# A change to a kernel

A Trainium2 kernel in raw Bass. Each change is traced through the code before it is run; then its result is given, and at the end why.

## The inputs

From the reference program:

~~~python
D_MODEL = 1024
BATCH = 1
SEQ = 256
DEPTH = 2
HEAD_DIM = 64
BLOCK_Q = 128
ROPE_THETA = 10000.0
LN_EPS = 1e-5
N_SB_HEADS = D_MODEL // (2 * HEAD_DIM)
N_DSA_HEADS = D_MODEL // (2 * HEAD_DIM)
N_IDX_HEADS = 4
IDX_DIM = 64
DSA_TOPK_MAX = 256
N_DIFF_HEADS = D_MODEL // (2 * HEAD_DIM)
DIFF_DIM = HEAD_DIM
D_FF = ((-(-8 * D_MODEL // 3)) + 255) // 256 * 256
SB_W = N_SB_HEADS * HEAD_DIM
DSA_W = N_DSA_HEADS * HEAD_DIM
EVEN_SPLITS = (SB_W, SB_W, SB_W, DSA_W, HEAD_DIM, HEAD_DIM, N_IDX_HEADS * IDX_DIM, IDX_DIM, N_IDX_HEADS)
EVEN_IN = sum(EVEN_SPLITS)
EVEN_OUT = SB_W + DSA_W
DIFF_W = N_DIFF_HEADS * 2 * DIFF_DIM
N_EVEN = (DEPTH + 1) // 2
N_ODD = DEPTH // 2
ALPHA = (2 * DEPTH) ** 0.25
BETA = (8 * DEPTH) ** -0.25
F32 = jnp.float32
DEPTH_2 = 1
N_META = 16
HGRN_HEADS = 8
HGRN_EXPAND = 128
HGRN_FDIM = HGRN_HEADS * HGRN_EXPAND
HGRN_VDIM = D_MODEL
HGRN_HEAD_V = HGRN_VDIM // HGRN_HEADS
CONV_DIM = D_MODEL
CONV_WIDTH = 3
D_FF_2 = 2816
FFN_CONV_WIDTH = 3
def setup_inputs(seed=0):
    out = dict(first_inputs(seed))
    for name, value in second_inputs(seed + 1).items():
        if name != "x":
            out[name + "_2"] = value
    return out
def setup_inputs(seed=0):
    import zlib
    import numpy as np
    out = dict(_drawn_inputs(seed))
    spreads = {}
    factors = {'lam_q1': 187.456,
     'lam_k1': 36.576,
     'lam_q2': 8.0,
     'lam_k2': 8.0,
     'subln_g': 8.0,
     'lb_param_2': 8.0,
     'attn_norm_w_2': 2.86,
     'hgrn_norm_w_2': 31.603,
     'ffn_norm_w_2': 13.736,
     'ffn_conv_b_2': 20.764,
     'final_norm_w_2': 21.499}
    for name, (base, spread) in spreads.items():
        noise = np.random.default_rng([zlib.crc32(name.encode()), seed]).standard_normal(out[name].shape)
        drawn = base * np.exp(spread * noise) if base else spread * noise
        out[name] = jnp.asarray(drawn.astype(out[name].dtype))
    for name, factor in factors.items():
        out[name] = (out[name] * factor).astype(out[name].dtype)
    return out
~~~

## The kernel

This version passes the check below. Parts that the changes do not touch are left out, as marked.

~~~python
import math
from contextlib import ExitStack
import numpy as np
import concourse.bass as bass
from concourse import mybir
F32 = mybir.dt.float32
F32R = mybir.dt.float32r
I32 = mybir.dt.int32
ALU = mybir.AluOpType
ACT = mybir.ActivationFunctionType
P = 128
D = 1024
KT = D // P
T1 = 256
META = 16
T2 = META + T1
FF = 2816
FT = FF // P
UNIT = 1024
RAW = 8
SPLIT = 4
LEAD = 3
DEPTH = 2
# ... lines 24 to 31 left out
LEVELS = (64, 32, 16, 8, 4, 2, 1)
ROUND = 1.5 * 2.0 ** 23
SEGMENTS = [
# ... lines 35 to 61 left out
START, SPLIT_UNITS = starts()
MOD_UNITS = SEGMENTS[0][1]
LATE_UNITS = 8
SECTIONS = 6 * DEPTH
SIDE = SECTIONS - 3
# ... lines 67 to 129 left out
def build(nc, weights, side_weights, xT, metaT, vecs, consts, positions, out):
    with ExitStack() as ctx:
        def sb(name, shape, dt=F32, on=ctx):
            return on.enter_context(nc.sbuf_tensor(name, shape, dt))
        def sem(name):
            return ctx.enter_context(nc.semaphore(name))
        raw = sb("raw", [P, RAW, UNIT])
        whi = sb("whi", [P, SPLIT, UNIT], F32R)
        wlo = sb("wlo", [P, SPLIT, UNIT], F32R)
        x = sb("x", [P, KT, T2])
        xa = sb("xa", [P, KT, T1])
        cst = sb("cst", [P, NCST])
        vec = sb("vec", [P, NVEC])
        mods = sb("mods", [P, 2 * 6 * KT])
        small = sb("small", [P, 96])
        affine = sb("affine", [P, 3, 4, KT])
# ... lines 146 to 154 stand in the diff
        meta_pairs = sb("meta_pairs", [META, HEADS, META])
        with ExitStack() as ffn:
            hhi = sb("hhi", [P, KT, T2], F32R, ffn)
            hlo = sb("hlo", [P, KT, T2], F32R, ffn)
            ahi = sb("ahi", [P, FT, T2], F32R, ffn)
            alo = sb("alo", [P, FT, T2], F32R, ffn)
        free_hhi = sb("free_hhi", [P, KT * T2])
        free_hlo = sb("free_hlo", [P, KT * T2])
# ... lines 163 to 180 stand in the diff
        def rec_tok(n):
            return side_conv[0:META, 0:D] if n == 0 else free_hhi[:, D * (n - 1):D * n]
        def state(n):
            return free_hlo[:, D * n:D * n + D]
# ... lines 185 to 188 left out
        load_done = [sem(f"load_done{n}") for n in range(RAW // 2)]
        acc_free = [sem(f"acc_free{n}") for n in range(4)]
        names = """hi_ready lo_ready units_done small_loaded cst_loaded x_loaded pos_loaded act_step dve_step pool_step
            csilu_ready first_used side_loaded0 side_loaded1 side_done side_used mods_done mods_ready affine_ready xa_ready x_norm h_f32 hhi_ready h_ready angles_ready trig_ready
            mean_ready d_ready sq_ready var_ready std_ready vt_mm vt_read rope_mm rope_done
# ... lines 194 to 200 left out
        S = {n: sem(n) for n in names}
        (hi_ready, lo_ready, units_done, small_loaded, cst_loaded, x_loaded, pos_loaded, act_step, dve_step, pool_step,
         csilu_ready, first_used, side_loaded0, side_loaded1, side_done, side_used, mods_done, mods_ready, affine_ready, xa_ready, x_norm, h_f32, hhi_ready, h_ready, angles_ready, trig_ready,
         mean_ready, d_ready, sq_ready, var_ready, std_ready, vt_mm, vt_read, rope_mm, rope_done,
# ... lines 205 to 218 left out
        def lin(i, m, per=8):
            return m if i is None else i * per + m
# ... lines 221 to 226 left out
            def wait(self, back=0):
                self.eng.wait_ge(self.s, lin(self.i, self.n - back, self.per))
        def each(eng, n, fn, head=0, tail=0, steps=None, per=0):
# ... lines 230 to 233 left out
            if rounds:
                first = steps.n if steps else 0
# ... lines 236 to 247 left out
        def unit_loaded(eng, i, m):
            c = (m + MOD_UNITS + (LATE_UNITS if m >= SEG["even"] else 0)) // RAW + 1
            eng.wait_ge(load_done[((m + MOD_UNITS) % RAW) // 2], lin(i, 16 * c, 16))
# ... lines 251 to 265 left out
        SEG = {name: n for name, n, _ in SEGMENTS}
# ... lines 267 to 270 left out
        def _(sp):
            sp.dma_start(vec[:, :], vecs).then_inc(small_loaded, 16)
            sp.dma_start(pos[:, :], positions.partition_broadcast(P)).then_inc(pos_loaded, 16)
            slots = RAW // 2
            def load(s, chunk):
                sp.dma_start(raw[:, 2 * s:2 * s + 2, :].rearrange("p a b -> p (a b)"), weights[chunk])\
                    .then_inc(load_done[s], 16)
# ... lines 278 to 283 left out
            for name, n, kind in SEGMENTS:
                first, split0, _ = START[name]
                chunks = min(n // 2, CHUNKS - slots - first // 2)
                def follow(i, j):
                    if kind == "mod":
                        sp.wait_ge(first_used, lin(i, (MOD_UNITS if name == "late" else 0) + 2 * j + 2))
                    else:
                        sp.wait_ge(lo_ready, lin(i, split0 + 2 * j + 2))
                    load((first // 2 + j) % slots, lin(i, first // 2 + j + slots, slots))
# ... lines 293 to 306 left out
        def _(act):
            st = Steps(act, act_step)
            A = nc.scalar.activation
            def split(i, m):
# ... lines 311 to 313 left out
                A(whi[:, m % SPLIT, :], raw[:, (m + MOD_UNITS) % RAW, :], ACT.Copy).then_inc(hi_ready, 1)
            def prime(seg):
                for m in range(LEAD):
                    split(None, START[seg][1] + m)
# ... lines 318 to 324 stand in the diff
            def copy_hi(H, t):
                for n in range(KT):
                    act.wait_ge(h_f32, 8 * H + n + 1)
                    A(hhi[:, n, 0:t], tile[:, n % 4, 0:t], ACT.Copy).then_inc(hhi_ready, 1)
            def norm(L, t, eps, deviations=True):
                view = x[:, :, T2 - t:T2]
                nc.scalar.preload_act_table_set("natural_log_exp_and_others")
                for half in range(2):
# ... lines 333 to 336 left out
                    elif L == 5:
                        for n in range(4 * half, 4 * half + 4):
                            acc_read(act, None, START["out2"][2] + n)
# ... lines 340 to 343 left out
                    sq = big[:, 0, 4 * half * t:4 * half * t + 4 * t].rearrange("p (k t) -> p k t", k=4)
# ... lines 345 to 362 left out
            act.wait_ge(small_loaded, 32)
            A(small[:, 0:KT], V("c", 0, KT), ACT.Silu).then_inc(csilu_ready, 1)
            act.wait_ge(angles_ready, 1)
            A(trig[:, 0, :], tile[:, 2, 0:T1], ACT.Sin).then_inc(trig_ready, 1)
# ... lines 367 to 374 stand in the diff
                    unit_done(act, i, m0 + j)
                    A(qkv[:, mine(i, j), 0:T1], acc[(a0 + j) % 4][:, 0:T1], ACT.Copy)\
                        .then_inc(acc_free[(a0 + j) % 4], 1)
                segment(seg, unit)
            to_qkv("even")
# ... lines 380 to 390 left out
            for h in range(HEADS):
# ... lines 392 to 394 left out
                e = lev[:, 0, 384 * (h % 2):384 * (h % 2) + 384]
# ... lines 396 to 400 left out
                if h >= 1:
                    stick_weights(h - 1)
                if h >= 3 and h % 2 == 1:
# ... lines 404 to 409 stand in the diff
                    act.wait_ge(idx_mm, 2 * qt + n + 1)
                    A(big[:, qt, 2 * n * w:2 * n * w + 2 * w], acc[2 * qt + n][:, 0:2 * w], ACT.Relu,
                      scale=0.125).then_inc(relu_done, 1)
            def softmax(t0, turns, comps, after):
                for t in range(turns + 3 * comps):
                    if t < turns:
                        w = P * ((t // comps) % 2 + 1)
                        act.wait_ge(s_masked, t0 + t + 1)
                        s = lev[:, 1, 256 * (t % 8):256 * (t % 8) + w]
                        A(s, s, ACT.Exp, bias=small[:, 16 + t % 8:17 + t % 8], scale=-1.0,
                          accum_out=small[:, 24 + t % 8:25 + t % 8]).then_inc(p_exp, 1)
                    g, r = divmod(t - 3 * comps + 1, comps)
                    if g >= 0 and r == 0 and g < 16:
# ... lines 423 to 428 left out
                        A(lev[:, 2, half], turned[g % 2][:, 0:w], ACT.Copy).then_inc(pt_ready, 1)
# ... lines 430 to 438 left out
            def ffn_tiles(seg, f, t):
                _, m0, a0 = START[seg]
# ... lines 441 to 444 left out
                def unit(i, j):
                    k = j // 2
                    if j % 2 == 0:
                        unit_done(act, i, m0 + j)
                        if k >= 2:
                            acc_read(act, i, a0 + j - 3)
                        A(side[:, k % 2, 0:t], acc[(a0 + j) % 4][:, 0:t], ACT.Silu)\
# ... lines 452 to 454 left out
                segment(seg, unit, head=4)
# ... lines 456 to 466 left out
            A(small[:, 52:54], aux[3][:, 0:2], ACT.Exp).then_inc(lam_exp, 1)
# ... lines 468 to 471 left out
            def diff_square(h):
                act.wait_ge(o_copied, h + 1)
                A(big[:, 1, 256 * h:256 * h + 256], big[:, 0, 256 * h:256 * h + 256], ACT.Square).then_inc(o_sq, 1)
# ... lines 475 to 479 left out
            for n in range(6):
# ... lines 481 to 487 left out
                if n >= 2:
                    k = n - 2
                    act.wait_ge(on_f32, k + 1)
                    A(hhi[:, 2 * k:2 * k + 2, 0:T1],
                      big[:, 0, 512 * k:512 * k + 512].rearrange("p (k t) -> p k t", k=2), ACT.Copy).then_inc(o_hi, 1)
# ... lines 493 to 501 left out
            def conv_unit(i, j):
# ... lines 503 to 506 left out
                if r == 0:
                    if k >= 2:
                        acc_read(act, i, a0c + j - 7)
                    A(side[:, k % 2, :], bank[:, 0:T2], ACT.Copy).then_inc(acc_free[(a0c + j) % 4], 1)
# ... lines 511 to 516 left out
            def gate_unit(i, j):
                k, r = divmod(j, 2)
                unit_done(act, i, m0g + j)
                if r == 0:
                    if k >= 2:
                        act.wait_ge(conv_out, 8 + k - 1)
                    A(side[:, k % 2, :], acc[(a0g + j) % 4][:, 0:T2], ACT.Sigmoid).then_inc(sig_ready, 1)
# ... lines 524 to 533 left out
            def qfv_unit(i, j):
                unit_done(act, i, m0q + j)
                b = (a0q + j) % 4
                if j < 8:
# ... lines 538 to 541 left out
                    A(side[:, j % 2, :], acc[b][:, 0:T2], ACT.Sigmoid).then_inc(sig_ready, 1)
# ... lines 543 to 546 left out
                else:
                    A(big[:, 2, (j - 16) * T2:(j - 15) * T2], acc[b][:, 0:T2], ACT.Copy).then_inc(acc_free[b], 1)
# ... lines 549 to 568 left out
            A(small[:, 80:88], G[:, :, META + P - 1], ACT.Exp).then_inc(last_exp, 1)
            for n in range(4):
                act.wait_ge(kd_mm, n + 1)
                rows = META if n < 2 else P
                A(lev[0:rows, 1, 512 * n:512 * n + 512], aux[n][0:rows, :], ACT.Copy).then_inc(kd_read, 1)
# ... lines 574 to 576 left out
            for h in range(HEADS):
                act.wait_ge(out_mm, h + 1)
                A(lev[:, 0, T2 * h:T2 * h + T2], acc[h % 4][:, 0:T2], ACT.Square).then_inc(head_sq, 1)
            for h in range(HEADS + 2):
                if h < HEADS:
# ... lines 582 to 584 left out
                    st(A(side[:, h % 2, :], aux[h % 2][:, 0:T2], ACT.Ln, bias=RMS_EPS))
                if 1 <= h <= HEADS:
                    st.wait(1 if h < HEADS else 0)
                    A(side[:, (h - 1) % 2, :], side[:, (h - 1) % 2, :], ACT.Exp, scale=-0.5).then_inc(head_std, 1)
# ... lines 589 to 591 left out
            segment("out2", lambda i, j: None)
            norm(5, T2, RMS_EPS, False)
            copy_hi(5, T2)
            _, m0f, a0f = START["ffn2"]
            def silu(i, k):
# ... lines 597 to 599 left out
                A(side[:, k % 2, :], conv[:, k % 2, :], ACT.Silu).then_inc(gate_act, 1)
# ... lines 601 to 615 left out
            segment("ffn2", ffn2_unit, head=4)
            high(None, FT - 2)
            high(None, FT - 1)
            segment("down2", lambda i, j: None)
            norm(6, T1, RMS_EPS, False)
        @block.vector
        def _(dve):
            st = Steps(dve, dve_step)
            v = nc.vector
            def split(i, m):
                dve.wait_ge(hi_ready, lin(i, m + 1))
                v.tensor_tensor(wlo[:, m % SPLIT, :], raw[:, (m + MOD_UNITS) % RAW, :], whi[:, m % SPLIT, :].bitcast(F32),
                                ALU.subtract).then_inc(lo_ready, 1)
            def prime(seg):
                for m in range(LEAD):
                    split(None, START[seg][1] + m)
# ... lines 632 to 638 stand in the diff
                    fn(i, j)
                each(dve, SEG[seg], unit, max(head, 4 if m0 == 0 else 0), LEAD if seg in ("even", "down2") else 0, steps, per)
            def low(dst, src, high):
                return v.tensor_tensor(dst, src, high.bitcast(F32), ALU.subtract)
            def add_mods(group, sections, parts):
                dve.wait_ge(mods_done, sections)
                for n, (a, b, one) in enumerate(parts):
                    bias = V("b_mod", a, b - a)
                    ins = v.scalar_tensor_tensor(mods[:, a:b], aux[3][:, a:b], float(one), bias, ALU.add, ALU.add)
                    if n == len(parts) - 1:
                        ins.then_inc(mods_ready, 1)
                dve.wait_ge(mods_ready, group)
# ... lines 651 to 660 left out
            MODULATION = {0: (0, 0), 1: (0, 3), 2: (1, 0), 3: (1, 3)}
            def modulate(H, n):
                layer, s = MODULATION[H]
                v.tensor_scalar(tile[:, n % 4, 0:T1], x[:, n, META:T2], M(layer, s + 1, n), M(layer, s, n),
                                ALU.mult, ALU.add).then_inc(h_f32, 1)
# ... lines 666 to 671 left out
            def prepare_affine(L):
                layer, s_ = MODULATION[L + 1]
                scale, shift = M(layer, s_ + 1, 0, 8), M(layer, s_, 0, 8)
# ... lines 675 to 677 left out
                v.tensor_tensor(affine[:, L, 1, :], affine[:, L, 1, :], shift, ALU.add).then_inc(affine_ready, 1)
# ... lines 679 to 707 left out
            st(v.tensor_scalar(turns, ang, 1.0 / (2 * math.pi), ROUND, ALU.mult, ALU.add))
            st.wait()
            st(v.tensor_scalar(turns, turns, -ROUND, None, ALU.add))
            for part in TWO_PI:
                st.wait()
                st(v.scalar_tensor_tensor(ang, turns, -part, ang, ALU.mult, ALU.add))
# ... lines 714 to 719 left out
            v.tensor_scalar(tile[:, 2, 0:T1], tile[:, 2, 0:T1], -1.0, math.pi / 2, ALU.mult, ALU.add)\
                .then_inc(angles_ready, 1)
            st(v.tensor_tensor(small[:, 72:80], V("lb", 0, KT), V("lb", KT, KT), ALU.max))
            st.wait()
            v.tensor_tensor(small[:, 56:64], V("lb", 0, KT), small[:, 72:80], ALU.subtract)
            v.tensor_tensor(small[:, 64:72], V("lb", KT, KT), small[:, 72:80], ALU.subtract).then_inc(lb_diff, 1)
            dve.wait_ge(lb_exp, 1)
            st(v.tensor_tensor(small[:, 72:80], small[:, 56:64], small[:, 64:72], ALU.add))
            st.wait()
            st(v.reciprocal(small[:, 72:80], small[:, 72:80]))
            st.wait()
            st(v.tensor_tensor(small[:, 56:64], small[:, 56:64], small[:, 72:80], ALU.mult))
            st.wait()
            st(v.tensor_scalar(small[:, 64:72], small[:, 56:64], -1.0, 1.0, ALU.mult, ALU.add))
            st(v.tensor_scalar(small[:, 48:49], V("subln_g"), 1.0 - LAMBDA_INIT, None, ALU.mult))
# ... lines 735 to 738 left out
            st(v.memset(mod_sums[0], 0.0))
            st(v.memset(mod_sums[1], 0.0))
            dve.wait_ge(csilu_ready, 1)
            st.wait()
            for u in range(MOD_UNITS):
                if u % 2 == 0:
                    dve.wait_ge(load_done[(u % RAW) // 2], 16 * (u // RAW + 1))
                if u >= 1:
                    dve.wait_ge(first_used, u)
# ... lines 748 to 773 stand in the diff
                    t_ = qkv[:, tr, 0:T1]
                    src = acc[r_ % 4][:, 256:512] if doubled else t_
                    a, b = big[:, 2, 512 * (r_ % 2):512 * (r_ % 2) + 256], big[:, 2, 512 * (r_ % 2) + 256:512 * (r_ % 2) + 512]
                    st(v.tensor_tensor(a, src, trig[:, 0, :], ALU.mult))
                    st(v.tensor_tensor(b, acc[r_ % 4][:, 0:256], trig[:, 1, :], ALU.mult))
# ... lines 779 to 784 stand in the diff
                    dve.wait_ge(sb_mm, h - 1)
                v.scalar_tensor_tensor(stick_w[h % 2], acc[h % 3][:, 0:384], 0.0,
                                       C("past_neg", 384), ALU.min, ALU.add).then_inc(xmin_done, 1)
            def out_low(g, n):
                dve.wait_ge(o_hi, g + 1)
                low(hlo[:, g, 0:T1], aux[n % 2][:, 0:T1], hhi[:, g, 0:T1]).then_inc(o_done, 1)
            for h in range(HEADS):
                dve.wait_ge(abs_done, h + 1)
                if h >= 2:
                    dve.wait_ge(tri_done, h - 1)
                s_ = side_conv[:, 384 * (h % 2):384 * (h % 2) + 384]
# ... lines 796 to 801 stand in the diff
                st.wait()
                v.tensor_tensor(s_, s_, C("past", 384), ALU.mult).then_inc(sp_ready, 1)
                if h >= 3 and h % 2 == 1:
# ... lines 805 to 810 stand in the diff
                st(v.tensor_scalar(small[:, 32 + 4 * qt:36 + 4 * qt], wi, 0.5, None, ALU.mult))
            st.wait()
            for n in range(4):
                for qt in range(2):
                    w = P * (qt + 1)
                    dve.wait_ge(relu_done, 2 * qt + n % 2 + 1)
                    sc = lev[:, 0, 256 * qt:256 * qt + w]
                    at_ = (2 * (n % 2) + n // 2) * w
                    rl = big[:, qt, at_:at_ + w]
                    wi = small[:, 32 + 4 * qt + n:33 + 4 * qt + n]
                    if n == 0:
                        st(v.tensor_scalar(sc, rl, wi, None, ALU.mult))
                    else:
                        st.wait(1)
                        st(v.scalar_tensor_tensor(sc, rl, wi, sc, ALU.mult, ALU.add))
            scores = [lev[:, 0, 256 * qt:256 * qt + P * (qt + 1)] for qt in range(2)]
            masks = [C("causal", P * (qt + 1), at=P * (1 - qt)) for qt in range(2)]
            for qt in range(2):
                st.wait(1)
                st(v.tensor_tensor(scores[qt], scores[qt], masks[qt], ALU.add))
            for n in range(TOPK // 8):
                for qt in range(2):
                    st.wait(1)
                    st(v.max(small[:, 40:48] if qt == 0 else small[:, 80:88], scores[qt]))
                for qt in range(2):
                    st.wait(1)
                    best = small[:, 40:48] if qt == 0 else small[:, 80:88]
# ... lines 838 to 841 left out
            for qt in range(2):
                st.wait(1)
                st(v.tensor_tensor(scores[qt], scores[qt], masks[qt], ALU.add))
            st.wait()
            def softmax(t0, turns, comps, mask, after):
                def scale(t):
                    dve.wait_ge(p_exp, t0 + t + 1)
                    inv = small[:, 32 + t % 8:33 + t % 8]
                    st(v.reciprocal(inv, small[:, 24 + t % 8:25 + t % 8]))
                    st.wait()
                    w = P * ((t // comps) % 2 + 1)
                    s = lev[:, 1, 256 * (t % 8):256 * (t % 8) + w]
# ... lines 854 to 857 left out
                    else:
                        st(v.tensor_tensor(inv, inv, small[:, 54:55], ALU.mult))
                        st.wait()
                        first = lev[:, 1, 256 * ((t - 1) % 8):256 * ((t - 1) % 8) + w]
                        v.scalar_tensor_tensor(first, s, inv, first, ALU.mult, ALU.add).then_inc(p_ready, 1)
                base = 0 if comps == 1 else 16
                for t in range(turns + 3 * comps + 1):
                    if t < turns:
# ... lines 866 to 869 left out
                        v.tensor_tensor_reduce(lev[:, 1, 256 * (t % 8):256 * (t % 8) + w], acc[t % 3][:, 0:w],
                                               mask((t // comps) % 2), -0.125, 3e38, ALU.add, ALU.min,
                                               small[:, 16 + t % 8:17 + t % 8]).then_inc(s_masked, 1)
# ... lines 873 to 875 left out
            dve.wait_ge(side_done, 3)
# ... lines 877 to 882 left out
            def residual_wide(seg, L, gate):
                _, m0, a0 = START[seg]
                def unit(i, j):
                    unit_done(dve, i, m0 + j)
                    bank = acc[(a0 + j) % 4]
                    if gate is not None:
                        v.scalar_tensor_tensor(x[:, j, META:T2], bank[:, 0:T1], M(*gate, j), xa[:, j, :],
                                               ALU.mult, ALU.add).then_inc(acc_free[(a0 + j) % 4], 1)
# ... lines 891 to 896 left out
            def residual_deep(seg, L, gate, base):
# ... lines 898 to 901 left out
                for n in range(KT):
# ... lines 903 to 907 left out
                    if gate is not None:
                        v.scalar_tensor_tensor(x[:, n, META:T2], bank[:, 0:T1], M(*gate, n), xa[:, n, :],
                                               ALU.mult, ALU.add).then_inc(y_read, 1)
                    else:
                        v.tensor_tensor(x[:, n, META:T2], bank[:, META:T2], x[:, n, META:T2], ALU.add)\
                            .then_inc(y_read, 1)
            def ffn_tiles(seg, f):
                _, m0, a0 = START[seg]
# ... lines 916 to 919 left out
                def unit(i, j):
# ... lines 921 to 924 left out
                    else:
                        unit_done(dve, i, m0 + j)
# ... lines 927 to 929 left out
                        v.tensor_tensor(tile[:, k % 4, 0:T1], side[:, k % 2, 0:T1], acc[(a0 + j) % 4][:, 0:T1],
                                        ALU.mult).then_inc(acc_free[(a0 + j) % 4], 1)
                segment(seg, unit, head=4)
                low_part(None, FT - 2)
                low_part(None, FT - 1)
            add_mods(2, 6, [(16, 24, 1), (24, 32, 0), (32, 48, 1)])
            prepare_affine(0)
            residual_wide("out0", 0, (0, 2))
            normalize(0)
            ffn_tiles("ffn0", 0)
            add_mods(3, 8, [(48, 56, 0), (56, 64, 1)])
# ... lines 941 to 943 left out
            def rope_tile(i, j):
                t = j - 3
                if i is None and not 0 <= t < 16:
# ... lines 947 to 949 left out
                a, b = (big[:, 2, 512 * (t % 2) + c:512 * (t % 2) + c + 256] for c in (0, 256))
                st(v.tensor_tensor(a, t_, trig[:, 0, :], ALU.mult))
                st(v.tensor_tensor(b, aux[t % 4][:, 0:256], trig[:, 1, :], ALU.mult))
# ... lines 953 to 959 stand in the diff
            dve.wait_ge(lam_exp, 1)
            st(v.tensor_tensor(small[:, 54:55], small[:, 53:54], small[:, 52:53], ALU.subtract))
            st.wait()
            st(v.tensor_scalar(small[:, 54:55], small[:, 54:55], -LAMBDA_INIT, None, ALU.add))
            st.wait()
            def diff_copy(h):
                dve.wait_ge(pv_mm, 16 + 2 * h + 2)
                v.tensor_copy(big[:, 0, 256 * h:256 * h + 256], aux[h % 2][:, 0:T1]).then_inc(o_copied, 1)
            def diff_out(t):
# ... lines 969 to 974 stand in the diff
                part = slice(512 * n, 512 * n + 512)
                dve.wait_ge(ms_std, n + 1)
                v.scalar_tensor_tensor(big[:, 0, part], big[:, 0, part], small[:, 48:49], big[:, 2, part],
                                       ALU.mult, ALU.mult).then_inc(on_f32, 1)
            for n in range(4):
                dve.wait_ge(o_hi, 8 + n + 1)
                low(hlo[:, 2 * n:2 * n + 2, 0:T1], big[:, 0, 512 * n:512 * n + 512].rearrange("p (k t) -> p k t", k=2),
# ... lines 982 to 987 stand in the diff
            def rms(L, H, w):
                dve.wait_ge(std_ready, L + 1)
                h_tiles(H, T2, lambda n: v.scalar_tensor_tensor(
                    tile[:, n % 4, :], x[:, n, :], V(w, n), rstd[:, :], ALU.mult, ALU.mult).then_inc(h_f32, 1))
            rms(4, 4, "attn_w")
            _, m0c, a0c = START["conv"]
            YB, GA, VT = (big[:, n, :].rearrange("p (k t) -> p k t", k=KT) for n in range(3))
            Q, K, G = (qkv[:, 8 * n:8 * n + 8, :] for n in range(3))
            def convolve(src, dst, w, bias):
                if bias is None:
                    st(v.tensor_scalar(dst, src[:, 2:2 + T2], w(2), None, ALU.mult))
                else:
                    st(v.tensor_scalar(dst, src[:, 2:2 + T2], w(2), bias, ALU.mult, ALU.add))
                st.wait()
                st(v.scalar_tensor_tensor(dst, src[:, 1:1 + T2], w(1), dst, ALU.mult, ALU.add))
                st.wait()
                return v.scalar_tensor_tensor(dst, src[:, 0:T2], w(0), dst, ALU.mult, ALU.add)
            def conv_unit(i, j):
# ... lines 1006 to 1009 left out
                if r == 1:
                    unit_done(dve, i, m0c + j)
                    acc_read(dve, i, a0c + j - 1)
                    v.tensor_tensor(padded[:, k % 2, 2:2 + T2], side[:, k % 2, :], bank[:, 0:T2], ALU.mult)\
# ... lines 1014 to 1016 left out
                    st(convolve(padded[:, k % 2, :], conv[:, k % 2, :],
                                lambda tap: vec[:, at(kk, wcol + KT * tap)], None))
                if r == 2:
                    unit_done(dve, i, m0c + j)
                    st.wait()
                    v.tensor_tensor(conv[:, k % 2, :], conv[:, k % 2, :], bank[:, 0:T2], ALU.mult)\
                        .then_inc(acc_free[b], 1)
                if r == 3:
                    acc_read(dve, i, a0c + j - 1)
                    acc_read(dve, i, a0c + j)
                    v.tensor_tensor(YB[:, kk, :], conv[:, k % 2, :], tile[:, k % 2, :], ALU.mult)\
                        .then_inc(conv_out, 1)
            dve.wait_ge(pads_ready, 1)
            segment("conv", conv_unit, head=8, steps=st, per=6)
            _, m0g, a0g = START["gates"]
# ... lines 1032 to 1046 left out
            def distances(n):
                b = LEVELS[n]
                g, m = level_blocks(n, G), level_blocks(n, level_tiles(n))
                first, second, end = (Ellipsis, slice(0, b)), (Ellipsis, slice(b, 2 * b)), (Ellipsis, slice(b - 1, b))
# ... lines 1051 to 1054 left out
            def qfv_unit(i, j):
                b = (a0q + j) % 4
                if j < 8:
                    unit_done(dve, i, m0q + j)
                    dve.wait_ge(sig_ready, 8 + j + 1)
                    v.tensor_tensor(Q[:, j, :], side[:, j % 2, :], acc[b][:, 0:T2], ALU.mult).then_inc(acc_free[b], 1)
                elif j < 16:
                    k = j - 8
                    acc_read(dve, i, a0q + j)
                    v.tensor_scalar(G[:, k, :], tile[:, j % 2, :], small[:, 64 + k:65 + k], small[:, 56 + k:57 + k],
                                    ALU.mult, ALU.add).then_inc(f_ready, 1)
                    dve.wait_ge(f_ready, k + 1)
                    v.tensor_scalar(K[:, k, :], G[:, k, :], -1.0, 1.0, ALU.mult, ALU.add).then_inc(k_ready, 1)
# ... lines 1068 to 1143 left out
            for h in range(HEADS + 3):
                if h < HEADS:
# ... lines 1146 to 1148 left out
                    v.tensor_tensor(conv[:, h % 2, :], VT[:, h, :], side[:, h % 2, :], ALU.mult).then_inc(head_scaled, 1)
# ... lines 1150 to 1197 left out
        def _(pe):
# ... lines 1199 to 1204 left out
            def wide(seg, t, ready=None, before=0, tiles=1, ahead=None, head=1):
                _, m0, a0 = START[seg]
# ... lines 1207 to 1220 left out
            def deep(seg, f, t):
                _, m0, a_end = START[seg]
# ... lines 1223 to 1236 left out
            def mod_section(s_):
                if s_ < 3:
                    pe.wait_ge(first_used, KT * (s_ + 1))
                else:
                    pe.wait_ge(side_done, s_ - 2)
                for k in range(KT):
                    q = KT * s_ + k
                    ins = mm(aux[3][:, q:q + 1], mod_sums[s_][:, P * k:P * k + P], C("ones", 1), start=True, stop=True)
                ins.then_inc(mods_done, 1)
            def stats(L, t, between=None, deviations=True):
                view = x[:, :, T2 - t:T2]
                if deviations:
                    for n in range(KT):
                        if L in NORM_WIDE:
                            acc_read(pe, None, START[NORM_WIDE[L]][2] + n)
                        else:
                            pe.wait_ge(y_read, 8 * NORM_DEEP[L] + n + 1)
                        ins = mm(aux[0][:, 0:t], C("mean"), view[:, n, :], start=n == 0, stop=n == KT - 1)
                    ins.then_inc(mean_ready, 1)
                if between:
                    between()
                for half in range(2):
                    pe.wait_ge(sq_ready, 2 * L + half + 1)
                    for n in range(4 * half, 4 * half + 4):
                        ins = mm(aux[1][:, 0:t], C("mean"), big[:, 0, n * t:n * t + t], start=n == 0, stop=n == KT - 1)
                ins.then_inc(var_ready, 1)
# ... lines 1263 to 1278 left out
            def rope(items, base):
                for r, (tr, doubled) in enumerate(items):
                    if r >= 4:
                        pe.wait_ge(rope_done, base + r - 3)
# ... lines 1283 to 1298 left out
            def suffix_sums(h):
                pe.wait_ge(sp_ready, h + 1)
                s_ = side_conv[:, 384 * (h % 2):384 * (h % 2) + 384]
                o = acc[h % 3]
                mm(o[:, 0:T1], C("tri"), s_[:, 0:T1], start=False, stop=False, skip_group_check=True)
                mm(o[:, P:T1], C("neg8"), s_[:, T1:384], start=False, stop=False, skip_group_check=True)
                mm(o[:, T1:384], C("tri"), s_[:, T1:384], start=False, stop=True, skip_group_check=True)\
# ... lines 1306 to 1314 left out
                mm(o[:, P:T1], even_tok(1)[:, 64 * h:64 * h + 64], w[:, T1:384], start=False, stop=True,
                   skip_group_check=True).then_inc(sb_mm, 1)
            pe.wait_ge(rope_done, 8)
            pe.wait_ge(vt_read, 3)
# ... lines 1319 to 1326 stand in the diff
                if h >= 1:
                    stick_sum(h - 1)
            stick_sum(HEADS - 1)
            pe.wait_ge(xmin_done, 8)
# ... lines 1331 to 1338 left out
            def softmax(t0, turns, comps, q_k, values, out_bank):
# ... lines 1340 to 1347 left out
                def turn(g):
# ... lines 1349 to 1352 left out
                    for s_ in range(g % 2 + 1):
                        ins = nc.tensor.transpose(turned[g % 2][:, P * s_:P * s_ + P],
                                                  lev[:, 1, 256 * (t % 8) + P * s_:256 * (t % 8) + P * s_ + P], C("ident"))
                    ins.then_inc(tp_mm, 1)
                def weigh(g):
# ... lines 1358 to 1360 left out
                    for s_ in range(n):
                        ins = mm(o, values(g, s_), lev[:, 2, 256 * (g % 2) + P * s_:256 * (g % 2) + P * s_ + P],
                                 start=s_ == 0, stop=s_ == n - 1)
# ... lines 1364 to 1376 left out
                return qkv[p0:p0 + 64, 12 + h // 2, :], qkv[p0:p0 + 64, 16, :]
            def sparse_out(g):
                h, qt = divmod(g, 2)
                if qt == 0 and h % 2 == 0:
# ... lines 1381 to 1386 stand in the diff
            wide("out0", T1, o_done)
            stats(0, T1)
            wide("ffn0", T1, h_ready, 8)
            mod_section(6)
            mod_section(7)
            pe.wait_ge(mods_ready, 3)
            deep("down0", 0, T1)
            stats(1, T1)
            def turn_tile(i, j):
                t = j - 2
                if i is None and not 0 <= t < 16:
                    return
                acc_read(pe, i, START["odd"][2] + t)
                pe.wait_ge(rope_done, lin(i, 8 + t - 3))
# ... lines 1401 to 1407 stand in the diff
            mm(aux[3][:, 0:2], C("ones", rows=64), small[0:64, 50:52], start=True, stop=True).then_inc(lam_sum, 1)
            for a in range(START["odd"][2] + 20, START["odd"][2] + 24):
                acc_read(pe, None, a)
# ... lines 1411 to 1423 left out
            softmax(16, 32, 2, diff_qk, lambda g, s_: diff_tok(s_)[:, P * (g // 2):P * (g // 2) + P], diff_out)
            pe.wait_ge(s_masked, 48)
            for n in range(4):
                pe.wait_ge(o_sq, 2 * n + 2)
# ... lines 1428 to 1434 stand in the diff
            stats(4, T2, None, False)
            wide("conv", T2, h_ready, 32)
            wide("gates", T2)
            wide("qfv", T2)
            VT = big[:, 2, :].rearrange("p (k t) -> p k t", k=KT)
            a0q = START["qfv"][2]
# ... lines 1441 to 1530 left out
        def _(pool):
# ... lines 1532 to 1535 left out
            def sum_section(e, last_chunk):
                total = mod_sums[3 + e]
                for k in range(KT):
# ... lines 1539 to 1549 left out
                    else:
                        ins.then_inc(side_done, 1)
                    if k % 2 == 1 and chunk + 2 <= last_chunk:
                        if k < KT - 1:
                            used.wait()
                        else:
                            pool.wait_ge(side_done, e + 1)
# ... lines 1557 to 1563 left out
            pool.wait_ge(first_used, MOD_UNITS - 2)
# ... lines 1565 to 1569 left out
            nc.gpsimd.tensor_scalar(xa[:, :, :], x[:, :, META:T2], ALPHA, 0.0, ALU.mult, ALU.add).then_inc(xa_ready, 1)
            pool.wait_ge(o_done, 8)
            pool.wait_ge(side_done, 3)
# ... lines 1573 to 1579 left out
            pool.wait_ge(side_done, 6)
# ... lines 1581 to 1590 left out
            for n in range(len(LEVELS)):
                pool.wait_ge(decay_ready, n + 1)
                m, k_ = level_blocks(n, level_tiles(n)), level_blocks(n, qkv[:, 8:16, :])
                first = (Ellipsis, slice(0, LEVELS[n]))
                nc.gpsimd.tensor_tensor(m[first], m[first], k_[first], ALU.mult).then_inc(level_k, 1)
# ... lines 1596 to 1605 left out
def kernel(**inputs):
# ... lines 1607 to 1612 left out
    even = np.concatenate([w_even, np.zeros((D, 20 * P - w_even.shape[1]), np.float32)], 1)
# ... lines 1614 to 1661 left out
~~~

## The check

Each version is built for the chip and then run in the instruction-level simulator with its race detector on. The run must end, and the outputs must be finite and agree with the reference within bounds. A version can fail by a data race, a semaphore race, a deadlock, NaN or inf, wrong values, a read of memory that it has not written, or a refusal by the build. The simulator fills memory that was never written with NaN and refuses most reads of bytes that still belong to an earlier tile. The race detector takes semaphore waits and drains, with what follows from them, as order. Queue order serves between TensorE's matmuls and transposes, except in the row-tile case below; on another engine it does not order a compute instruction's write after an earlier compute instruction's read, whatever the distance. It also counts as data races, when nothing orders them, two engines on one PSUM bank and 32-partition quadrant, reads included; two matmuls from different row tiles of one tiling mode into one bank and quadrant; and two Pool instructions in which different Q7 cores both read or both write the same 16 partitions, the cores being counted from each operand's start partition. A wait on an engine's compute instruction covers its earlier compute instructions. Most reads of SBUF or PSUM bytes last written under another tensor's name are refused, padding included.

## Change 1, to the kernel above

~~~diff
--- before.py
+++ after.py
@@ -146,9 +146,9 @@
         pos = sb("pos", [P, T1], I32)
         trig = sb("trig", [P, 2, T1])
         tile = sb("tile", [P, 4, T2])
-        pairs_of = sb("side_conv", [P, 4, T2])
-        side = pairs_of[:, 0:2, :]
-        conv = pairs_of[:, 2:4, :]
+        beside = sb("side_conv", [P, 4, T2])
+        side = beside[:, 0:2, :]
+        conv = beside[:, 2:4, :]
         padded = sb("padded", [P, 2, 2 + T2])
         std = sb("std", [P, T2])
         rstd = sb("rstd", [P, T2])
@@ -163,18 +163,18 @@
         qkv = sb("qkv", [P, 24, T2])
         big = sb("big", [P, 3, KT * T2])
         lev = sb("lev", [P, 3, KT * T2])
+        side_conv = beside[:, :, :].rearrange("p k t -> p (k t)")
         def flat4(a):
             return qkv[:, a:a + 4, :].rearrange("p k t -> p (k t)")[:, 0:D]
         mod_sums = [
             flat4(0), flat4(4),
-            big[:, 0, 0:D], big[:, 1, 0:D], flat4(20), lev[:, 0, 1088:1088 + D],
+            big[:, 2, 0:D], big[:, 1, 0:D], flat4(20), lev[:, 0, 1088:1088 + D],
             lev[:, 0, 0:D], lev[:, 0, 1088:1088 + D],
-            big[:, 2, 1088:1088 + D], lev[:, 0, 0:D], lev[:, 0, 1088:1088 + D], big[:, 1, 0:D],
+            big[:, 2, 1088:1088 + D], lev[:, 0, 0:D], lev[:, 0, 1088:1088 + D], side_conv[:, 0:D],
         ]
         mod_ring = [lev[:, 1, 0:2 * D], lev[:, 2, 0:2 * D]]
         def even_tok(n):
             return big[:, n, 1088:1600]
-        side_conv = pairs_of[:, :, :].rearrange("p k t -> p (k t)")
         stick_w = [big[:, n, 1600:1984] for n in range(2)]
         def diff_tok(n):
             return free_hlo[:, D * n:D * n + D]
@@ -318,7 +318,7 @@
             def segment(seg, fn, head=0, steps=None, per=0):
                 m0 = START[seg][1]
                 def unit(i, j):
-                    if i is not None or m0 + j + LEAD < SPLIT_UNITS:
+                    if i is not None or m0 + j + LEAD < (SEG["even"] if seg == "even" else SPLIT_UNITS):
                         split(i, m0 + j + LEAD)
                     fn(i, j)
                 each(act, SEG[seg], unit, max(head, 4 if m0 == 0 else 0), LEAD if seg in ("even", "down2") else 0, steps, per)
@@ -367,8 +367,8 @@
             A(trig[:, 1, :], tile[:, 3, 0:T1], ACT.Sin).then_inc(trig_ready, 1)
             act.wait_ge(lb_diff, 1)
             A(small[:, 56:72], small[:, 56:72], ACT.Exp).then_inc(lb_exp, 1)
+            prime("even")
             copy_hi(0, T1)
-            prime("even")
             def to_qkv(seg):
                 _, m0, a0 = START[seg]
                 def unit(i, j):
@@ -404,6 +404,7 @@
                     stick_out(h // 2 - 1)
             stick_weights(HEADS - 1)
             stick_out(3)
+            prime("out0")
             for qt in range(2):
                 w = P * (qt + 1)
                 for n in range(2):
@@ -632,7 +633,7 @@
             def segment(seg, fn, head=0, steps=None, per=0):
                 m0 = START[seg][1]
                 def unit(i, j):
-                    if i is not None or m0 + j + LEAD < SPLIT_UNITS:
+                    if i is not None or m0 + j + LEAD < (SEG["even"] if seg == "even" else SPLIT_UNITS):
                         if m0 + j + LEAD >= SPLIT:
                             dve.wait_ge(units_done, lin(i, m0 + j + LEAD - SPLIT + 1))
                         split(i, m0 + j + LEAD)
@@ -748,26 +749,21 @@
                 total = mod_sums[u // KT]
                 v.scalar_tensor_tensor(total, raw[:, u % RAW, :], small[:, u % KT:u % KT + 1], total,
                                        ALU.mult, ALU.add).then_inc(first_used, 1)
+            prime("even")
             add_mods(1, 2, [(0, 8, 0), (8, 16, 1)])
             dve.wait_ge(x_loaded, 32)
             dve.wait_ge(trig_ready, 2)
             h_tiles(0, T1, lambda n: modulate(0, n))
-            prime("even")
             nothing = lambda i, j: None
-            def late_sum(i, j):
-                if i is None and j == SEG["even"] - LEAD - 1:
-                    first = START["late"][0]
-                    st(v.memset(mod_sums[2], 0.0))
-                    st.wait()
-                    for k in range(KT):
-                        u = first + k
-                        if k % 2 == 0:
-                            dve.wait_ge(load_done[(u % RAW) // 2], 16 * (u // RAW + 1))
-                        if k >= 1:
-                            dve.wait_ge(first_used, MOD_UNITS + k)
-                        v.scalar_tensor_tensor(mod_sums[2], raw[:, u % RAW, :], small[:, k:k + 1], mod_sums[2],
-                                               ALU.mult, ALU.add).then_inc(first_used, 1)
-            segment("even", late_sum)
+            def late_sum(k):
+                u = START["late"][0] + k
+                if k % 2 == 0:
+                    dve.wait_ge(load_done[(u % RAW) // 2], 16 * (u // RAW + 1))
+                if k >= 1:
+                    dve.wait_ge(first_used, MOD_UNITS + k)
+                v.scalar_tensor_tensor(mod_sums[2], raw[:, u % RAW, :], small[:, k:k + 1], mod_sums[2],
+                                       ALU.mult, ALU.add).then_inc(first_used, 1)
+            segment("even", nothing)
             def rope(items, base):
                 for r_, (tr, doubled) in enumerate(items):
                     dve.wait_ge(rope_mm, base + r_ + 1)
@@ -779,6 +775,9 @@
                     st.wait()
                     v.tensor_tensor(t_, a, b, ALU.add).then_inc(rope_done, 1)
             rope(EVEN_ROPE, 0)
+            dve.wait_ge(rope_done, 8)
+            st(v.memset(mod_sums[2], 0.0))
+            st.wait()
             def stick_exponents(h):
                 dve.wait_ge(tri_done, h + 1)
                 if h >= 2:
@@ -796,6 +795,7 @@
                 st(v.tensor_scalar(s_, acc[h % 3][:, 0:384], 0.125, 0.0, ALU.mult, ALU.max))
                 if h >= 1:
                     stick_exponents(h - 1)
+                late_sum(h)
                 dve.wait_ge(soft_done, h + 1)
                 st.wait()
                 st(v.tensor_tensor(s_, s_, lev[:, 0, 384 * (h % 2):384 * (h % 2) + 384], ALU.add))
@@ -805,6 +805,7 @@
                     out_low(h // 2 - 1, h // 2 - 1)
             stick_exponents(HEADS - 1)
             out_low(3, 3)
+            prime("out0")
             dve.wait_ge(vt_read, 3)
             for qt in range(2):
                 wi = even_tok(2)[:, 256 + 128 * qt + 64:256 + 128 * qt + 68]
@@ -953,7 +954,7 @@
                 st.wait()
                 v.tensor_tensor(t_, a, b, ALU.add).then_inc(rope_done, 1)
             segment("odd", rope_tile, head=3, steps=st, per=16)
-            add_mods(4, 12, [(64, 72, 1), (72, 80, 0), (80, 96, 1)])
+            add_mods(4, 11, [(64, 72, 1), (72, 80, 0), (80, 88, 1)])
             prepare_affine(2)
             v.tensor_tensor(small[0:64, 50:52], vec[0:64, VEC["lam"]:VEC["lam"] + 4:2],
                             vec[0:64, VEC["lam"] + 1:VEC["lam"] + 4:2], ALU.mult).then_inc(lam_prod, 1)
@@ -969,6 +970,7 @@
                 h, r = divmod(t - 9, 4)
                 if r == 0 and 0 <= h < 7:
                     diff_copy(h)
+            dve.wait_ge(side_done, SIDE)
             softmax(16, 32, 2, lambda qt: masks[qt], diff_out)
             diff_copy(7)
             for n in range(4):
@@ -982,6 +984,7 @@
                     hhi[:, 2 * n:2 * n + 2, 0:T1]).then_inc(o_done, 1)
             residual_wide("out1", 2, (1, 2))
             normalize(2)
+            add_mods(5, 12, [(88, 96, 1)])
             ffn_tiles("ffn1", 1)
             residual_deep("down1", 3, (1, 5), 1)
             normalize(3, last=True)
@@ -1319,8 +1322,8 @@
             logits(0)
             logits(1)
             for h in range(HEADS):
-                if h in (3, 5, 7):
-                    mod_section(2 + (h - 3) // 2)
+                if h in (4, 6):
+                    mod_section(1 + h // 2)
                 suffix_sums(h)
                 if h + 2 < HEADS:
                     logits(h + 2)
@@ -1381,6 +1384,7 @@
                     pe.wait_ge(o_done, 4 + h // 2 - 1)
                 p0 = 64 * (h % 2)
                 return aux[(h // 2) % 2][p0:p0 + 64, P * qt:P * qt + P]
+            mod_section(2)
             mod_section(5)
             pe.wait_ge(relu_done, 4)
             softmax(0, 16, 1, sparse_qk, lambda g, s_: even_tok(2)[:, P * s_ + 64:P * s_ + P], sparse_out)
@@ -1401,7 +1405,7 @@
                 mm(aux[t % 4][:, 0:256], C("rot"), qkv[:, mine(i, t), 0:T1], start=True, stop=True).then_inc(rope_mm, 1)
             wide("odd", T1, h_ready, 16, ahead=turn_tile, head=2)
             pe.wait_ge(rope_done, 24)
-            for s_ in range(8, SECTIONS):
+            for s_ in range(8, SECTIONS - 1):
                 mod_section(s_)
             pe.wait_ge(mods_ready, 4)
             pe.wait_ge(lam_prod, 1)
@@ -1428,7 +1432,7 @@
                 mm(acc[n][:, :], C("mean_v"), big[:, 1, 512 * n:512 * n + 512], start=True, stop=True)\
                     .then_inc(ms_mm, 1)
             wide("out1", T1, o_done, 8, 2)
-            stats(2, T1)
+            stats(2, T1, lambda: mod_section(11))
             wide("ffn1", T1, h_ready, 24)
             deep("down1", 1, T1)
             stats(3, T1)
~~~

### Trace

1. The diff, in order.
- `pairs_of` becomes `beside`; the tensor is still named "side_conv". The flat view `side_conv` moves above `mod_sums`.
- `mod_sums[2]` moves from big[:,0,0:1024] to big[:,2,0:1024]; `mod_sums[11]` moves from big[:,1,0:1024] to side_conv[:,0:1024].
- ACT and DVE `segment`: "even" stops splitting at SEG["even"].
- ACT and DVE: `prime("even")` comes earlier, and `prime("out0")` is new after the stick loop.
- DVE: `late_sum` runs once per head; the memset follows `rope(EVEN_ROPE, 0)`.
- `add_mods(4, 11)` and `add_mods(5, 12)` replace `add_mods(4, 12)`; there is a new wait on side_done >= SIDE.
- PE: sections 3 and 4 at h = 4, 6; section 2 before section 5; section 11 inside `stats(2)`. Bank aux[3].

2. Names. `rec_tok` and the stick code use `side_conv`, which is a view of the same tensor "side_conv", 4*272 = 1088 columns. 0:1024 fits. The bytes have no second tensor name, so no read falls under another name.

3. Early prime. ACT splits 0, 1, 2 right after `lb_exp`. `unit_loaded` for m=0 gives c = 16//8+1 = 3 on load_done[0], value 48. SP reaches that load through first_used increments of the 16 modulation sums. DVE issues all of those before its own `prime("even")`, which waits hi_ready 1..3. ACT needs only small_loaded, angles_ready and lb_diff first, the last two issued earlier on DVE. `copy_hi` then waits h_f32, which DVE gives after the prime. No cycle forms here.

4. Does a looped "even" trip split beyond unit 19? w_even is padded to 20*128 columns, so SEG["even"] is 20. The tail is LEAD = 3, so looped j is at most 16 and splits at most 19. With i None, `m0 + j + LEAD < 20` stops j = 17..19. Both engines carry the same condition, so splits 0..19 happen once each.

5. Late chunks. "late" starts at raw unit 36. k=0: slot 4, load_done[2] >= 16*5 = 80, chunk 18. k=4: u=40, load_done[0] >= 96, chunk 20. k=6: u=42, load_done[1] >= 96, chunk 21. Chunk 18 replaces chunk 14 (units 12, 13) after lo_ready 14, and chunk 21 replaces chunk 17 after lo_ready 20. All those splits lie in "even", so the late sums cannot starve. SP then waits first_used 18, 20, 22, 24 and loads chunks 22..25. Those increments come from `late_sum(1)`, (3), (5), (7).

6. `prime("out0")`: m = 20 needs c = (20+16+8)//8+1 = 6 on load_done[2], value 96. That is chunk 22, released by first_used 18. DVE has issued all eight late sums by then. ACT reaches its prime after `stick_out(3)`, and DVE reaches its own after `out_low(3, 3)`, which needs only o_hi. Neither waits on the other's later work. Inside "out0", the first unit splits 23, so 20..22 are not repeated.

7. Is wlo slot 0 free for split 20? DVE's `prime` has no units_done wait. DVE has however waited rope_mm and tri_done, increments of PE instructions after every "even" matmul, and MATMULs complete in program order. The wait covers unit 16's reads. ACT waited `unit_done` for all 20 units in `to_qkv`. The slots are free.

8. Section 2 in big[:,2,0:1024]. Even rope uses exactly those columns for a and b. `dve.wait_ge(rope_done, 8)` waits for the eighth add, so its reads are finished; `st(v.memset(...))` and `st.wait()` close the write before `late_sum(0)`. Later sums chain with first_used >= 16+k. even_tok(2) begins at 1088 and section 8 occupies 1088:2112; relu writes big planes 0 and 1. The next writer of these columns is odd rope, after `add_mods(2, 6)` waited mods_done 6. The later `st.wait()` in the stick loop still covers s_.

9. PE order. h=4 gives 1+2 = 3, h=6 gives 4, then 2 and 5. mods_done reaches 6 with sections 0..5, as `add_mods(2, 6)` needs. `mod_section(2)` waits first_used 24, which `late_sum(7)` meets with no help from later PE work. Relu's overwrite of big[:,1] waits idx_mm, issued after the head loop and so after section 3.

10. add_mods counts. Sections 8, 9, 10 bring mods_done to 11 and cover columns 64..87: M(1,2), M(1,3), M(1,4). `prepare_affine(2)` needs M(1,3) and M(1,4), both present. Column 88..95 is M(1,5), first used by `residual_deep("down1")`, after `add_mods(5, 12)`. mods_ready reaches 5 in turn.

11. The dropped wait: `add_mods(4, 12)` had also ensured that Pool was finished with mod_ring, which is lev[:,1] and lev[:,2]. Does softmax overwrite it? `dve.wait_ge(side_done, SIDE)` with SIDE = 9 now precedes DVE's writes to lev[:,1]. ACT's Exp follows s_masked, and its copy to lev[:,2] follows p_ready through tp_mm. Ordered.

12. Section 11 on aux[3]. ACT read aux[3][:,0:2] for lam_exp; DVE waited lam_exp before the softmax whose s_masked PE awaits, so no bank conflict with that read. stats(2) uses aux[0] and aux[1]. Could "down1" overwrite aux[3] before DVE's `add_mods(5)` reads it? That call ends in `dve.wait_ge(mods_ready, 5)` ahead of `ffn_tiles("ffn1")`, and the down matmuls consume alo tiles and splits that DVE produces after it. The waits in `deep` are left out, but that data dependency stands.

13. Section 11 in side_conv. The readers afterwards are PE in stats(2); ACT's next write to `side` follows unit_done of "ffn1", later on PE, so WAR holds. No diff-attention line printed writes side or conv. The earlier side: Pool's sum must follow the last DVE read of `side` in "ffn0". If Pool waits only mods_done 8 (sections 6 and 7, issued after the ffn0 matmuls), the last DVE reads are not covered; if it waits mods_ready 3, `add_mods(3, 8)` comes after them and covers all. Those Pool lines (1573 to 1590) are left out, so this stays unproven either way.

14. Deadlock through SIDE: Pool's waits are untouched, and the old section 11 had to finish before the same softmax, so nothing later on DVE can be needed.

15. Weighing. No printed line yields a fault. The riskiest access is Pool's write of side_conv after ffn0, whose closing wait is unprinted; a data race there is the one residual. For big[:,2], `dve.wait_ge(rope_done, 8)` closes the overlap. The forecast is a pass, with a data race as the alternative.

Verdict before the run: it passes the check (chance of passing: 75 in 100).

### Result

The version passed the check.

## Why change 1 passed

A near version failed with a data race:

~~~text
RaceCondition: Single-core race (core 0)
WRITE(lev) without proper synchronization with prior op READ(lev) which is Pool instruction #187, but this WRITE is only synchronized with Pool instructions through #167.
Prior Instruction I-12055 :  PL TensorTensor wait:S[side_used]>=120 out=[dt.float32@side_conv_set:[[1088, 128], [1, 1024]]] in=[dt.float32@side_conv_set:[[1088, 128], [1, 1024]], dt.float32@lev_set+2176:[[6528, 128], [1, 1024]]] op=AluOpType.add  update:S[side_used]++1
[cut]
~~~

From that version to this one:

~~~diff
--- before.py
+++ after.py
@@ -971,4 +971,5 @@
                 if r == 0 and 0 <= h < 7:
                     diff_copy(h)
+            dve.wait_ge(side_done, SIDE)
             softmax(16, 32, 2, lambda qt: masks[qt], diff_out)
             diff_copy(7)
~~~

The fragile place is the reuse of `mod_ring`, which is `lev[:, 1, 0:2 * D]` and `lev[:, 2, 0:2 * D]`. Pool reads it while summing section 11, and the odd softmax writes its turns into `lev[:, 1, ...]`.

The passing kernel had `add_mods(4, 12)`. It waited on twelve mods_done, and the last of these came from a `mod_section(11)` that had itself waited on side_done 9. All Pool sums were therefore over before softmax. The change lowers this to `add_mods(4, 11)`, which implies only side_done 8, and moves `mod_section(11)` into `stats(2, T1, ...)`, after softmax.

`dve.wait_ge(side_done, SIDE)`, with SIDE = 12 - 3 = 9, restores the order directly. ACT's writes follow it through s_masked and the transposes.

The near version lacks only that line. Its message names a Pool TensorTensor adding lev offset 2176 (plane 1, column 0) into side_conv, which is the new `mod_sums[11]`. The write was ordered only through Pool #167, while the read is #187. The writer is not named; it is likely DVE's `tensor_tensor_reduce` into `lev[:, 1, ...]`.

The deciding rule comes from the check and the message: a write must be ordered by a semaphore after another engine's earlier read.

On a chip. No chip run of this version is shown, and a pass in the simulator leaves that open.

The trace in hindsight. The forecast was right. Step 11 decided it: it noticed the wait lost with `add_mods(4, 12)`, asked whether softmax overwrites `mod_ring`, and closed that with the line the near version lacks. Steps 10 and 14 support it, with columns 64 to 87 for sections 8 to 10 and no cycle through SIDE.

Step 13 rested on left-out Pool lines for the start of section 11's writes to side_conv, and step 12 partly on left-out waits in `deep`. The pass settles both doubts for the simulator's race detector. Step 15 ranked side_conv as riskiest, whereas the near run failed on lev.

To carry over. When a consumer's wait is lowered and its last section moved later, list every buffer whose reuse the old count also protected, staging rings included, and find a new wait on the producer before each overwrite.
